# A change to a kernel

A Trainium2 kernel in Tile for eight cores. Each change is traced through the code before it is run; then its result is given, and at the end why.

## The inputs

From the reference program:

~~~python
D_MODEL = 1024
BATCH = 1
SEQ = 256
DEPTH = 2
GRID_W = 64
CTX_LEN = 256
EPS = 1e-6
GLA_HEADS = 4
GLA_DK = 64
GLA_DV = 128
GLA_GATE_RANK = 16
GLA_GATE_NORM = 16.0
GLA_CHUNK = 64
MLA_HEADS = 4
MLA_NOPE = 128
MLA_ROPE = 64
MLA_V = 128
MLA_Q_RANK = 256
MLA_KV_RANK = 128
MLA_SCALE = (MLA_NOPE + MLA_ROPE) ** -0.5
ROPE_BASE = 10000.0
Q_BLOCK = 128
GLA_QK_W = GLA_HEADS * GLA_DK
GLA_V_W = GLA_HEADS * GLA_DV
MLA_V_W = MLA_HEADS * MLA_V
D_MIX = GLA_V_W + MLA_V_W
IN_PARTS = (('gla_q', GLA_QK_W), ('gla_k', GLA_QK_W), ('gla_v', GLA_V_W),
            ('gla_gf', GLA_GATE_RANK), ('gla_gb', GLA_GATE_RANK), ('gla_r', GLA_V_W),
            ('mla_cq', MLA_Q_RANK), ('mla_ckv', MLA_KV_RANK), ('mla_kr', MLA_ROPE))
D_IN = sum(w for _, w in IN_PARTS)
ALL_PARTS = tuple(n for n, _ in IN_PARTS)
CTX_STATE_PARTS = ('gla_k', 'gla_v', 'gla_gf', 'gla_gb', 'mla_ckv', 'mla_kr')
D_FF_DENSE = 2816
N_EXPERTS = 8
TOP_K = 2
D_FF_EXPERT = 3584
N_MOE = DEPTH // 2
def setup_float32(seed: int = 0) -> dict:
    key = jax.random.key(0)
    ks = iter(jax.random.split(key, 32))
    nrm = lambda shape, scale: jax.random.normal(next(ks), shape, jnp.float32) * scale
    gain = lambda shape: 1.0 + 0.02 * jax.random.normal(next(ks), shape, jnp.float32)
    D = D_MODEL
    return {
        'x': nrm((BATCH, SEQ, D), 1.0),
        'c': nrm((BATCH, D), 1.0),
        'ctx': nrm((BATCH, CTX_LEN, D), 1.0),
        'c_ctx': nrm((D,), 1.0),
        'w_mod': nrm((DEPTH, D, 6 * D), 0.5 * D ** -0.5),
        'b_mod': nrm((DEPTH, 6 * D), 0.02),
        'ln1_g': gain((DEPTH, D)),
        'ln2_g': gain((DEPTH, D)),
        'w_in': nrm((DEPTH, D, D_IN), D ** -0.5),
        'w_gla_g2': nrm((DEPTH, 2, GLA_GATE_RANK, GLA_QK_W), GLA_GATE_RANK ** -0.5),
        'b_gla_g2': nrm((DEPTH, 2, GLA_QK_W), 0.1),
        'gla_norm_g': gain((DEPTH, GLA_DV)),
        'mla_q_norm_g': gain((DEPTH, MLA_Q_RANK)),
        'w_uq': nrm((DEPTH, MLA_Q_RANK, MLA_HEADS * (MLA_NOPE + MLA_ROPE)), MLA_Q_RANK ** -0.5),
        'mla_kv_norm_g': gain((DEPTH, MLA_KV_RANK)),
        'w_ukv': nrm((DEPTH, MLA_KV_RANK, MLA_HEADS * (MLA_NOPE + MLA_V)), MLA_KV_RANK ** -0.5),
        'w_out': nrm((DEPTH, D_MIX, D), D_MIX ** -0.5),
        'ffn_w_gate': nrm((N_DENSE, D, D_FF_DENSE), D ** -0.5),
        'ffn_w_up': nrm((N_DENSE, D, D_FF_DENSE), D ** -0.5),
        'ffn_w_down': nrm((N_DENSE, D_FF_DENSE, D), D_FF_DENSE ** -0.5),
        'router_w': nrm((N_MOE, D, N_EXPERTS), D ** -0.5),
        'exp_w_gate': nrm((N_MOE, N_EXPERTS, D, D_FF_EXPERT), D ** -0.5),
        'exp_w_up': nrm((N_MOE, N_EXPERTS, D, D_FF_EXPERT), D ** -0.5),
        'exp_w_down': nrm((N_MOE, N_EXPERTS, D_FF_EXPERT, D), D_FF_EXPERT ** -0.5),
        'final_norm_g': gain((D,)),
    }
def setup_float32(seed=0):
    import zlib
    import numpy as np
    out = dict(_drawn_inputs(seed))
    spreads = {}
    factors = {'ln1_g': 4.993,
     'ln2_g': 4.263,
     'b_gla_g2': 4.007,
     'gla_norm_g': 6.498,
     'mla_q_norm_g': 8.0,
     'mla_kv_norm_g': 8.0,
     'final_norm_g': 2.855}
    for name, (base, spread) in spreads.items():
        noise = np.random.default_rng([zlib.crc32(name.encode()), seed]).standard_normal(out[name].shape)
        drawn = base * np.exp(spread * noise) if base else spread * noise
        out[name] = jnp.asarray(drawn.astype(out[name].dtype))
    for name, factor in factors.items():
        out[name] = (out[name] * factor).astype(out[name].dtype)
    return out
def setup_inputs():
    return {k: jnp.asarray(v).astype(jnp.bfloat16) for k, v in setup_float32(0).items()}
~~~

## The kernel

This version passes the check below. Parts that the changes do not touch are left out, as marked.

~~~python
import ml_dtypes
import numpy as np
import concourse.bass as bass
from concourse import mybir
BF = mybir.dt.bfloat16
F16 = mybir.dt.float16
F32 = mybir.dt.float32
FR = mybir.dt.float32r
I32 = mybir.dt.int32
A = mybir.AluOpType
ACT = mybir.ActivationFunctionType
AX = mybir.AxisListType
# ... lines 13 to 16 left out
KB = 1024
# ... lines 18 to 34 left out
def const_tables():
# ... lines 36 to 62 left out
    cs = np.zeros((128, 512), np.float32)
# ... lines 64 to 67 left out
def kernel(tc, ins, outs):
    nc = tc.nc
    V, S, T, GP, SP = nc.vector, nc.scalar, nc.tensor, nc.gpsimd, nc.sync
# ... lines 71 to 75 left out
    with sp_cm as sp, ar_cm as ar, ps_cm as pp, tc.manual_schedule():
        def at(slot, shape, dt, name, off=0):
            return ar.tile(shape, dt, name=name, offset=slot * 8 * KB + off)
        def bank(dt=F32):
            return pp.tile([128, 512 if dt in (F32, FR) else 1024], dt, name="bank", tag="bank")
        def mm(out, lhsT, rhs, start, stop):
            return T.matmul(out, lhsT=lhsT, rhs=rhs, start=start, stop=stop)
        gate = [None]
        def dma(eng, out, in_):
            i = eng.dma_start(out=out, in_=in_)
            if gate[0] is not None:
                tc.add_manual_dep(i.ins, gate[0].ins.name, SYNC, reason="keep the DMA queue free for exchanges")
            return i
# ... lines 89 to 109 left out
        identb = sp.tile([128, 128], BF, name="identb")
        GP.memset(identb[:], 1.0)
        GP.affine_select(out=identb[:], in_=identb[:], pattern=[[-1, 128]], compare_op=A.is_equal, fill=0.0,
                         base=0, channel_multiplier=1)
        w0 = at(5, [128, 8, 512], FR, "w0")
# ... lines 115 to 126 left out
        epsc = sp.tile([128, 1], F32, name="epsc")
        V.memset(epsc[:], EPS)
        junkw = sp.tile([128, 512], BF, name="junkw")
        V.memset(junkw[:], 0.0)
        def warm(n):
            ps = bank()
            for i in range(n):
                mm(ps[:], junkw[:, 0:128], junkw[:], i == 0, i == n - 1)
# ... lines 135 to 152 left out
        def mod_sum(psv, ntile, o):
            sb = sp.tile([128, ntile, 2], F32, name=f"ms{ntile}")
# ... lines 155 to 158 left out
        with tc.collective(replica_groups=G, shared_outs=allrecv, sems=26) as cc:
            semi = iter(cc.sems)
            def send(dst, src, **kw):
                s = next(semi)
                n = cc.remote_dma_broadcast_einops(dst, src, remote_sem=s, **kw)
                return dst, s, n
            def recv(h):
                dst, s, n = h
                cc.wait_inc(s, n, acquire=[dst])
            ss = sp.tile([128, 4], F32, name="ss")
            rs = sp.tile([128, 4], F32, name="rs")
            rsh = sp.tile([128, 4], F16, name="rsh")
            rsl = sp.tile([128, 4], F32, name="rsl")
            dg = at(19, [128, 4, 2, 128], F16, "dg", off=4096)
# ... lines 173 to 179 left out
            def rstds(c):
                s2 = slice(2 * c, 2 * c + 2)
                S.activation(rs[:, s2], ss[:, s2], ACT.Ln, scale=1.0 / 1024, bias=epsc[:])
                S.activation(rs[:, s2], rs[:, s2], ACT.Exp, scale=-0.5)
                V.tensor_copy(rsh[:, s2], rs[:, s2])
                V.tensor_tensor(rsl[:, s2], rs[:, s2], rsh[:, s2], A.subtract)
# ... lines 186 to 190 left out
            m0i = mod_sum(psmv, 2, m0[:])
# ... lines 192 to 203 left out
            def load_win(l, dst, sel):
                v = ins["w_in"][l].rearrange("(k p) c -> p k c", p=128)
                for i in sel:
                    dma(SP, dst[:, :, dst_[i]:dst_[i] + wid[i]], v[:, :, bass.ds(offs[i], wid[i])])
            wi0 = at(15, [128, 8, 512], BF, "wi0")
# ... lines 209 to 221 left out
            cs = sp.tile([128, 512], F32, name="cs")
# ... lines 223 to 231 left out
            wout = [at(8, [128, 1024], BF, f"wout{l}", off=2048 * l) for l in range(2)]
            dma(SP, wout[0][:], ins["w_out"][0])
            wfg = at(9, [128, 8, 352], BF, "wfg")
            wfu = at(9, [128, 8, 352], BF, "wfu", off=5632)
            wfd = at(9, [128, 3, 1024], BF, "wfd", off=11264)
            actf = at(9, [128, 3, 512], F16, "actf", off=17408)
            dma(SP, wfg[:], ins["ffn_w_gate"][0].rearrange("(k p) c -> p k c", p=128))
            dma(SP, wfu[:], ins["ffn_w_up"][0].rearrange("(k p) c -> p k c", p=128))
            dma(SP, wfd[:, 0:2, :], ins["ffn_w_down"][0, 0:256].rearrange("(k p) c -> p k c", p=128))
            dma(SP, wfd[0:96, 2, :], ins["ffn_w_down"][0, 256:352])
# ... lines 242 to 272 stand in the diff
            vT = sp.tile([128, 144], F32, name="vT")
# ... lines 274 to 279 stand in the diff
            recv(hnd0)
            r0 = rc0[:].rearrange("p r t c -> p (r t) c")
            V.tensor_tensor(b1[0][:], r0[:, 0:8, :], bc2(vT1[:, 0:8], 8), A.add)
            tmpa = sp.tile([128, 8, 2], F32, name="tmpa")
            V.tensor_tensor(tmpa[:], r0[:, 8:16, :], bc2(vT1[:, 8:16], 8), A.add)
            V.scalar_tensor_tensor(a1[0][:], tmpa[:], 1.0, bc2(vT1[:, 96:104], 8), A.add, A.mult)
# ... lines 286 to 288 left out
            GP.tensor_copy(w0[:, :, 0:128], wi0[:, :, 0:128])
            GP.tensor_copy(w0[:, :, 384:448], wi0[:, :, 384:448])
            GP.tensor_copy(cst[:], cbt[:, 0:N_FR * 128])
            GP.tensor_copy(w0[:, :, 128:256], wi0[:, :, 128:256])
            wg2r = sp.tile([128, 2, 128], FR, name="wg2r")
            wkvr = sp.tile([128, 2, 256], FR, name="wkvr")
# ... lines 295 to 301 stand in the diff
                for k in range(2):
                    g = vT2[:, 10 + 2 * l + k:11 + 2 * l + k]
                    GP.tensor_scalar(wuqr[:, l, k, :], wuqb[:, l, k, 0:128], g, None, A.mult)
                    GP.tensor_scalar(wr2[:, l, k, 0:64], wuqb[:, l, k, 128:192], g, None, A.mult)
                    src = wuqb[:, l, k, 128:192].rearrange("p (h a d) -> p h a d", h=2, a=2)
# ... lines 307 to 314 stand in the diff
                    for f in (f0, f0 + 1):
                        for t in range(2):
                            o = ps[:, (f - f0) * 256 + t * 128:(f - f0) * 256 + (t + 1) * 128]
                            xs = xt[:, 2 * c + t, f * 128:(f + 1) * 128]
                            mm(o, xs, dg[:, 2 * c + t, 0, :], True, False)
# ... lines 320 to 330 stand in the diff
            V.tensor_copy(identh[:], identb[:])
            c80 = sp.tile([128, 1], F32, name="c80")
            V.memset(c80[:], 80.0)
            mixs = [sp.tile([128, 8, 64], F16, name="mix0"), sp.tile([128, 8, 32], F16, name="mix1")]
            mr = sp.tile([128, 10, 2], F32, name="mr")
            SC = 16
            def scr(i, nm, dt=F32, w=512):
                return ar.tile([128, w], dt, name=nm, offset=int(SC * 8 * KB + i * 2 * KB))
            def proj(ps, w, c, h, n, mid=None):
                for a_ in range(0, n, 256):
                    for k in range(8):
                        mm(ps[:, a_:a_ + 256], w[:, k, c:c + 128], h(k, a_, a_ + 256), k == 0, k == 7)
                    if mid is not None and a_ == 0:
                        mid()
            def mods(t0, t1, st):
                if "ps" not in st:
# ... lines 347 to 357 stand in the diff
                st = {"n": L}
                v4 = lambda t: t[:].rearrange("p (b d) -> p b d", d=128)
                n4 = lambda t: t[:, 0:nq].rearrange("p (b d) -> p b d", d=128)
                gF = scr(3, L + "gF", FR)
                gB = scr(4, L + "gB", FR)
                SS = scr(10, L + "SS", FR)
                ss3 = SS[:].rearrange("p (c d) -> p c d", d=128)
                ss3f = SS[:].bitcast(F32).rearrange("p (c d) -> p c d", d=128)
                cod = scr(0, L + "cod", FR)
                V.memset(cod[:].bitcast(F32), 1.0)
                GP.memset(gF[:].bitcast(F32), 0.0)
# ... lines 369 to 376 stand in the diff
                psB, psP = bank(), bank()
                def gates():
                    for b in range(4):
                        mm(psP[:, b * 128:(b + 1) * 128], cod[:, b * 128:(b + 1) * 128], wg2r[:, l, :], True, True)
                proj(psB, w, 0, h, 512, gates)
# ... lines 382 to 402 left out
                kh = scr(8, L + "kh", FR)
                V.tensor_tensor(kh[:], psk[:], e3[:], A.mult)
                ps2, psV, psq, psk2 = bank(), bank(), bank(), bank()
                for b in range(4):
                    c = slice(b * 128, (b + 1) * 128)
                    mm(ps2[:, c], v4(gF)[:, b, :], cb(C_TF), True, False)
# ... lines 409 to 418 stand in the diff
                x1 = scr(2, L + "x1")
                V.tensor_tensor(n4(x1), n4(ps2), hb_[:, 0:nb].unsqueeze(2).to_broadcast([128, nb, 128]), A.subtract)
                V.tensor_scalar(x1[:, 0:nq], x1[:, 0:nq], 640.0, -640.0, A.min, A.max)
                mm(psq[:, 0:nq], cb(C_EQ), qk[:, 0:nq], True, True)
                mm(psk2[:, 0:nq], cb(C_EK), qk[:, 0:nq], True, True)
# ... lines 424 to 434 left out
                V.tensor_tensor(qh[:, 0:nq], psq[:, 0:nq], e2[:, 0:nq], A.mult)
                V.tensor_tensor(qt[:, 0:nq], psq[:, 0:nq], eq[:, 0:nq], A.mult)
                V.tensor_tensor(kt[:, 0:nq], psk2[:, 0:nq], ek[:, 0:nq], A.mult)
                psD = bank()
                proj(psD, w, 256, h, nq)
                lr = scr(15, L + "lr")
# ... lines 441 to 448 stand in the diff
                    mm(pf[:, c], kt[0:64, c], qt[0:64, c], True, True)
# ... lines 450 to 455 stand in the diff
                    f, fn, b, bn = seqf[i], seqf[i + 1], seqb[i], seqb[i + 1]
                    V.scalar_tensor_tensor(ss3[0:64, fn, :], ss3f[0:64, f, :], e2[0:64, f * 128 + 127:f * 128 + 128],
                                           kvc(f)[0:64, :], A.mult, A.add)
                    V.scalar_tensor_tensor(ss3[64:128, bn, :], ss3f[64:128, b, :], e2[64:128, b * 128:b * 128 + 1],
                                           kvc(b)[64:128, :], A.mult, A.add)
                amf = scr(7, L + "amf", FR)
# ... lines 462 to 466 left out
                for b in range(nb):
                    c = slice(b * 128, (b + 1) * 128)
                    mm(po[:, c], ss3[:, b, :], qh[:, c], True, False)
                    mm(po[:, c], v4(vv)[:, b, :], amf[:, c], False, False)
                    mm(po[:, c], v4(vv)[:, b, :], amb[:, c], False, True)
# ... lines 472 to 490 stand in the diff
                    V.tensor_tensor(mv[:, c], t3(rg), t3(ln_), A.mult)
            def mla(l, h, w, nq):
                L = f"m{l}"
                nblk = nq // 128
# ... lines 495 to 501 stand in the diff
                psA, psB, psC0, psS = bank(), bank(), bank(), bank()
                proj(psA, w, 0, h, 512)
                sqk = scr(0, L + "sqk", FR)
                S.activation(sqk[:], psA[:], ACT.Square)
                proj(psB, w, 384, h, 512, lambda: mm(psS[:], ones, sqk[:], True, True))
                rk = scr(1, L + "rk")
                S.activation(rk[:], psS[:], ACT.Ln, scale=1.0 / 128, bias=epsc[:])
                S.activation(rk[:], rk[:], ACT.Exp, scale=-0.5)
                ckn = scr(2, L + "ckn", FR)
                V.tensor_tensor(ckn[:], psA[:], rk[:], A.mult)
                krs = scr(3, L + "krs", FR)
                V.tensor_copy(krs[:], psB[:])
                psK, psKn = bank(), bank()
# ... lines 515 to 525 stand in the diff
                sq1 = scr(11, L + "sqq1", FR)
                V.tensor_copy(cq0[:, 0:nq], psC0[:, 0:nq])
                S.activation(sq0[:, 0:nq], psC0[:, 0:nq], ACT.Square)
                psC1, psVv, psK2 = bank(), bank(), bank()
                def vals():
# ... lines 531 to 543 stand in the diff
                    mm(psQn[:, 0:nq], wuqr[:, l, j, :], cq[j][:, 0:nq], j == 0, j == 1)
                for j in range(2):
                    mm(psQr[:, 0:nq], wr2[:, l, j, :], cq[j][:, 0:nq], j == 0, j == 1)
                Qn = scr(13, L + "Qn", FR)
                S.copy(Qn[:, 0:nq], psQn[:, 0:nq])
                Q2 = scr(14, L + "Q2", FR)
                V.tensor_tensor(Q2[:, 0:nq], psQr[:, 0:nq], cs[:, 0:nq], A.mult)
                psq = bank()
                for b in range(nblk):
                    for j in range(2):
                        mm(psq[:, 2 * b:2 * b + 2], sqq[j][:, b * 128:(b + 1) * 128], ones[:, 0:2], j == 0, j == 1)
                rq = scr(12, L + "rq", F32, w=8)
# ... lines 556 to 563 stand in the diff
                    q = slice(b * 128, (b + 1) * 128)
                    p = bank()
                    n = 512 - k0(b)
                    mm(p[:, 0:n], Qn[:, q], Kn[:, k0(b):512], True, False)
                    mm(p[:, 0:n], Q2[:, q], K2[:, k0(b):512], False, True)
                    sc[b] = p
                def rowmax(b):
                    n = 512 - k0(b)
# ... lines 572 to 578 stand in the diff
                def norm(b):
# ... lines 580 to 594 stand in the diff
                def pv(b):
                    c = b // 2
                    if c not in psO:
                        psO[c] = bank()
                    q = slice((b % 2) * 128, (b % 2) * 128 + 128)
                    nkb = (512 - k0(b)) // 128
                    for j in range(nkb):
# ... lines 602 to 624 stand in the diff
                    norm(3)
# ... lines 626 to 631 stand in the diff
                with cmp.Else():
# ... lines 633 to 648 stand in the diff
                r = sp.tile([128, nt], F32, name=nm + "rstd", tag="nrstd")
                S.activation(r[:], ps[:, 0:nt], ACT.Ln, scale=1.0 / 1024, bias=epsc[:])
                S.activation(r[:], r[:], ACT.Exp, scale=-0.5)
                return r
            def modulate(out, x, r, nt, a, b, nm, after=None):
                c = nt // 32
                xa = sp.tile([128, 8, nt], F32, name=nm + "xa", tag="nxa")
                for i, fs in enumerate(HALF):
                    V.tensor_tensor(x4(xa[:, fs, :]), x4(x[:, fs, :]), bch(a, fs, c), A.mult)
                last = None
                for i, fs in enumerate(HALF):
                    V.tensor_tensor(xa[:, fs, :], xa[:, fs, :], r[:].unsqueeze(1).to_broadcast([128, 4, nt]), A.mult)
                    last = V.tensor_tensor(x4(out[:, fs, :]), x4(xa[:, fs, :]), bch(b, fs, c), A.add)
# ... lines 662 to 666 left out
            def out_proj(l, nt, after):
                hs_ = []
                last = None
                mx = mixs[l][:].rearrange("p s t -> p (s t)")
                n = 8 * nt
                for p in range(4):
                    pt = scr(4 + p, f"op{l}_{p}", F16, w=2 * n)
                    for f2 in range(2):
                        f = 2 * p + f2
                        pd = bank()
                        mm(pd[:, 0:n], wout[l][:, f * 128:(f + 1) * 128], mx, True, True)
                        last = (S.copy if f2 == 0 else V.tensor_copy)(pt[:, f2 * n:(f2 + 1) * n], pd[:, 0:n])
                    hs_.append(send(rc1[l][p][:], pt[:].rearrange("p (f s c) -> p f s c", f=2, s=8),
                                    rearrange="R p f S c -> S p R f c"))
# ... lines 681 to 701 stand in the diff
            for f in range(8):
                T.transpose(psx[:, f * 64:(f + 1) * 64], xo[:, f * 128:(f + 1) * 128], identb[0:64, 0:64])
            V.tensor_copy(xres[:].rearrange("p f t -> p (f t)"), psx[:, 0:512])
            warm(3)
# ... lines 706 to 721 left out
            h2 = sp.tile([128, 8, 64], F16, name="h2s0", tag="hsend")
            r = gated_norm(x1, op, mod[0, 2], 64, "n2_0")
            S.preload_act_table_set("silu_and_others")
# ... lines 725 to 731 stand in the diff
                            vT1[:, 48:96].rearrange("p (r t) -> p r t", t=6).unsqueeze(3)
                            .to_broadcast([128, 8, 6, 2]), A.add)
            for p in range(6):
                mod[1, p] = mtile[:, 32 + p * 8:40 + p * 8, :]
            a1[1] = gain(1, 1, 104, "a1_1")
            a2[1] = gain(1, 4, 120, "a2_1")
            b1[1] = mod[1, 0]
# ... lines 739 to 746 stand in the diff
            pg0 = bank()
# ... lines 748 to 767 left out
            lastc = None
            for p in range(4):
                pt = scr(4 + p, f"part{p}", F16, w=1024)
                for f2 in range(2):
                    f = 2 * p + f2
# ... lines 773 to 776 left out
                    lastc = (S.copy if f2 == 0 else V.tensor_copy)(pt[:, f2 * 512:(f2 + 1) * 512], pd[:])
# ... lines 778 to 785 stand in the diff
            h1 = sp.tile([128, 8, 64], F16, name="h1s", tag="hsend")
# ... lines 787 to 796 stand in the diff
            recv(hs_[0])
# ... lines 798 to 805 stand in the diff
            op = gather_sum(hop, rc1[1], 32)
            r = gated_norm(x3, op, g1[1], 32, "r2")
            hb = sp.tile([128, 8, 32], BF, name="hb")
            hf = sp.tile([128, 8, 32], F32, name="hf")
            warm(4)
            modulate(hf, x3, r, 32, a2[1], b2[1], "n2_1")
# ... lines 812 to 814 left out
            tm = at(16, [16, 2, 1024], BF, "tm", off=22 * KB)
# ... lines 816 to 828 left out
            S.activation(dd[:, :, 0:1], dd[:, :, 0:1], ACT.Exp)
            for j in range(2):
# ... lines 831 to 842 stand in the diff
            V.tensor_tensor(w12[:, :, 1:2], w12[:, :, 0:1], dd[:, :, 0:1], A.mult)
# ... lines 844 to 848 left out
            V.tensor_tensor(cmb[:, :, 0, :], cmb[:, :, 0, :], cmb[:, :, 1, :], A.max)
# ... lines 850 to 861 stand in the diff
                return ar.tile(shape, dt, name=nm, offset=MS * 8 * KB + off)
# ... lines 863 to 865 left out
            V.tensor_scalar(msk[:].unsqueeze(2), tmc[:, :, bass.ds(pid, 1)], 0.0, None, A.is_gt)
# ... lines 867 to 873 left out
            cnt = sp.tile([128, 1], I32, name="cnt")
# ... lines 875 to 885 left out
            def dmm(out, lhsT, rhs, start, stop):
                return T.matmul(out.shape_from_register(sr), lhsT=lhsT, rhs=rhs.shape_from_register(sr), start=start,
                                stop=stop)
            recv(htm)
            hs = msc(2 * KB, [128, 8, 256], BF, "hs")
            for f in range(0, 8, 2):
                ps = eb[f // 2]
                for f2 in range(2):
                    for j in range(2):
                        dmm(ps[:, f2 * 256:(f2 + 1) * 256], tmr[:, j, (f + f2) * 128:(f + f2 + 1) * 128], sel[:, j, :],
                            j == 0, j == 1)
                (S.copy if f % 4 else V.tensor_copy)(hs[:, f:f + 2, :].rearrange("p f c -> p (f c)"), ps[:])
            V.tensor_copy(cw[:].unsqueeze(2), tmc[:, :, bass.ds(pid, 1)])
            V.tensor_tensor(cw[:].unsqueeze(2), cw[:].unsqueeze(2), tmc[:, :, bass.ds(pid + 8, 1)], A.add)
# ... lines 900 to 906 stand in the diff
                    pg, pu = eb[nb_ % 5], eb[(nb_ + 1) % 5]
                    nb_ += 2
                    for z in range(2):
                        c = (2 * q + z) * 128
                        for k in range(8):
                            dmm(pg[:, z * 256:(z + 1) * 256], etile["g", i][:, k, c:c + 128], hs[:, k, :], k == 0, k == 7)
                    for z in range(2):
                        c = (2 * q + z) * 128
                        for k in range(8):
                            dmm(pu[:, z * 256:(z + 1) * 256], etile["u", i][:, k, c:c + 128], hs[:, k, :], k == 0, k == 7)
                    sgm = msc(21 * KB + (q % 2) * 2 * KB, [128, 512], F32, f"sgm{i}_{q}")
# ... lines 918 to 926 stand in the diff
            for j in range(2):
                for ct in range(2):
                    T.transpose(pw[:, ct * 256 + j * 128:ct * 256 + (j + 1) * 128], selw[:, j, ct * 128:(ct + 1) * 128],
                                identb[:])
# ... lines 931 to 933 left out
            def down(p):
                py = eb[(nb_ + p) % 5]
# ... lines 936 to 943 stand in the diff
                pys[p] = yst
            def scatter(p):
                yst = pys[p]
                pt = bank(BF)
                for f2 in range(2):
# ... lines 949 to 960 left out
                hp.append(send(rc7[p][:].rearrange("p r f (j c) -> p r f j c", j=2), zv,
                               rearrange="R p f j S c -> S p R f j c"))
            down(0)
            for p in range(1, 4):
# ... lines 965 to 984 stand in the diff
            for j in range(2):
                recv(hos[j])
                (SP if j else S).dma_start(out=ov[j], in_=outall[:, j, :])
~~~

## The check

Each version is built for the chip and then run in the instruction-level simulator with its race detector on. The run must end, and the outputs must be finite and agree with the reference within bounds. A version can fail by a data race, a semaphore race, a deadlock, NaN or inf, wrong values, a read of memory that it has not written, or a refusal by the build. The simulator fills memory that was never written with NaN and refuses most reads of bytes that still belong to an earlier tile. Tile gives a tile its slot at its first write; tiles of one tag take their slots in the order in which the code first writes them, while other ready work may be reordered; a deadlock over slots is found when the kernel is built.

## Change 1, to the kernel above

~~~diff
--- before.py
+++ after.py
@@ -242,31 +242,35 @@
             gv = ins["exp_w_gate"][0, 0].rearrange("(k p) f -> p k f", p=128)
             uv = ins["exp_w_up"][0, 0].rearrange("(k p) f -> p k f", p=128)
             dv = ins["exp_w_down"][0, 0].rearrange("(k p) f -> p k f", p=128)
-            order = [x for i in range(7) for x in (("g", i), ("u", i))] + [("d", i) for i in range(7)]
-            slots = [3, 4, 5, 6, 0, 1, 2, 7, 9, 10, 11, 12, 13, 14, 15, 8, 3, 4, 5, 6, 0]
+            slots = [3, 4, 5, 6, 0, 1, 2, 7, 9, 10, 11, 12, 13, 14, 15, 8, 3, 4, 5, 6, 0, 1]
+            pieces = []
+            for n in range(22):
+                if n < 14:
+                    kind, i = "gu"[n % 2], n // 2
+                    src = (gv if kind == "g" else uv)[:, :, i * 512:(i + 1) * 512]
+                    shape = [128, 8, 512]
+                else:
+                    kind, i = "d", n - 14
+                    k0_, k1_ = (0, 16) if i % 2 == 0 else (16, 28)
+                    src = dv[:, k0_:k1_, (i // 2) * 256:(i // 2 + 1) * 256]
+                    shape = [128, k1_ - k0_, 256]
+                h = shape[1] // 2
+                pieces.append((n, kind, i, shape, src[:, 0:h, :], slice(0, h)))
+                pieces.append((n, kind, i, shape, src[:, h:, :], slice(h, shape[1])))
             etile = {}
-            def load_expert(n, g=None):
-                kind, i = order[n]
+            done = [0]
+            def load_pieces(cnt, g=None):
                 gate[0] = g
-                if kind == "d":
-                    t = at(slots[n], [128, 4, 1024], BF, f"ed{i}")
-                    src = dv[:, i * 4:(i + 1) * 4, :]
-                else:
-                    t = at(slots[n], [128, 8, 512], BF, f"e{kind}{i}")
-                    src = (gv if kind == "g" else uv)[:, :, i * 512:(i + 1) * 512]
-                etile[kind, i] = t
-                h = t.shape[1] // 2
-                dma(SP, t[:, 0:h, :], src[:, 0:h, :])
-                dma(SP, t[:, h:, :], src[:, h:, :])
+                for n, kind, i, shape, src, sl in pieces[done[0]:done[0] + cnt]:
+                    if (kind, i) not in etile:
+                        etile[kind, i] = at(slots[n], shape, BF, f"e{kind}{i}")
+                    dma(SP, etile[kind, i][:, sl, :], src)
+                done[0] += cnt
             rstds(0)
             for t in range(2):
                 V.tensor_scalar(dg[:, t, 0, :], identb[:], rs[:, t:t + 1], None, A.mult)
                 V.tensor_scalar(dg[:, t, 1, :], identb[:], rsl[:, t:t + 1], None, A.mult)
             squares(1)
-            rstds(1)
-            for t in range(2, 4):
-                S.activation(dg[:, t, 0, :], identb[:], ACT.Copy, scale=rs[:, t:t + 1])
-                S.activation(dg[:, t, 1, :], identb[:], ACT.Copy, scale=rsl[:, t:t + 1])
             psv1 = bank(BF)
             T.transpose(psv1[:, 0:128], vr1[:], identb[:])
             T.transpose(psv1[:, 128:144], vr2[0:16, :], identb[0:16, 0:16])
@@ -274,6 +278,10 @@
             V.tensor_copy(vT[:], psv1[:, 0:144])
             vT1, vT2 = vT[:, 0:128], vT[:, 128:144]
             bc2 = lambda ap, n: ap.unsqueeze(2).to_broadcast([128, n, 2])
+            rstds(1)
+            for t in range(2, 4):
+                S.activation(dg[:, t, 0, :], identb[:], ACT.Copy, scale=rs[:, t:t + 1])
+                V.tensor_scalar(dg[:, t, 1, :], identb[:], rsl[:, t:t + 1], None, A.mult)
             a1, b1 = [None, None], [None, None]
             b1[0] = sp.tile([128, 8, 2], F32, name="b1_0")
             a1[0] = sp.tile([128, 8, 2], F32, name="a1_0")
@@ -295,7 +303,7 @@
             wuqr = sp.tile([128, 2, 2, 128], FR, name="wuqr")
             wr2 = sp.tile([128, 2, 2, 128], FR, name="wr2")
             GP.tensor_copy(wg2r[:], wg2b[:])
-            conv_last = lambda: GP.tensor_copy(w0[:, :, 256:384], wi0[:, :, 256:384])
+            GP.tensor_copy(w0[:, :, 256:384], wi0[:, :, 256:384])
             def fold_kv(l):
                 GP.tensor_scalar(wkvr[:, l, :], wukvb[:, l, :], vT2[:, 14 + l:15 + l], None, A.mult)
             def fold_q(l):
@@ -307,8 +315,13 @@
                     dst = wr2[:, l, k, 64:128].rearrange("p (h a d) -> p h a d", h=2, a=2)
                     GP.tensor_scalar(dst[:, :, 0, :], src[:, :, 1, :], g, -1.0, A.mult, A.mult)
                     GP.tensor_scalar(dst[:, :, 1, :], src[:, :, 0, :], g, None, A.mult)
+            gate[0] = m0i
+            wi1 = at(15, [128, 8, 512], BF, "wi1")
+            load_win(1, wi1, [0, 1, 2, 3, 4])
+            dma(SP, wout[1][:], ins["w_out"][1])
+            rtb = sp.tile([128, 8, 8], BF, name="rtb")
+            dma(SP, rtb[:], ins["router_w"][0].rearrange("(k p) e -> p k e", p=128))
             h0 = at(3, [128, 8, 512], FR, "h0")
-            warm(6)
             for c in range(2):
                 for f0 in range(0, 8, 2):
                     ps = bank()
@@ -320,11 +333,11 @@
                             mm(o, xs, dg[:, 2 * c + t, 1, :], False, True)
                     for f in (f0, f0 + 1):
                         src = ps[:, (f - f0) * 256:(f - f0 + 1) * 256]
-                        if c == 0:
-                            V.tensor_scalar(h0[:, f, 0:256], src, a1[0][:, f, 0:1], b1[0][:, f, 0:1], A.mult, A.add)
+                        dst = h0[:, f, c * 256:(c + 1) * 256]
+                        if (f // 2) % 2 == 0:
+                            V.tensor_scalar(dst, src, a1[0][:, f, c:c + 1], b1[0][:, f, c:c + 1], A.mult, A.add)
                         else:
-                            S.activation(h0[:, f, 256:512], src, ACT.Identity, scale=a1[0][:, f, 1:2],
-                                         bias=b1[0][:, f, 1:2])
+                            S.activation(dst, src, ACT.Identity, scale=a1[0][:, f, c:c + 1], bias=b1[0][:, f, c:c + 1])
             ones = cb(C_ONE)
             onesb = cbf(C_ONE)
             identh = sp.tile([128, 128], F16, name="identh")
@@ -347,11 +360,12 @@
                     st["ps"] = bank()
                 psv = st["ps"][:, 0:40].rearrange("p (t c) -> p t c", c=4)
                 mod_mm(psv, wmr, t0, t1)
-                if t1 == 10:
-                    sb = scr(0, st["n"] + "mrs", F32, w=20)
-                    sbv = sb[:].rearrange("p (t c) -> p t c", c=2)
-                    V.tensor_copy(sbv, psv[:, :, 2:4])
-                    V.tensor_tensor(mr[:], psv[:, :, 0:2], sbv, A.add)
+            def mods_sum(st):
+                psv = st["ps"][:, 0:40].rearrange("p (t c) -> p t c", c=4)
+                sb = scr(0, st["n"] + "mrs", F32, w=20)
+                sbv = sb[:].rearrange("p (t c) -> p t c", c=2)
+                V.tensor_copy(sbv, psv[:, :, 2:4])
+                V.tensor_tensor(mr[:], psv[:, :, 0:2], sbv, A.add)
             def gla(l, h, w, nq):
                 L = f"g{l}"
                 nb = nq // 128
@@ -369,8 +383,6 @@
                 GP.memset(gB[:].bitcast(F32), 0.0)
                 GP.memset(ss3f[0:64, 2, :], 0.0)
                 GP.memset(ss3f[64:128, 3, :], 0.0)
-                if l == 0:
-                    conv_last()
                 psA = bank()
                 proj(psA, w, 384, h, 512)
                 S.copy(cod[0:32, :], psA[0:32, :])
@@ -409,10 +421,10 @@
                     mm(ps2[:, c], v4(gB)[:, b, :], cb(C_TB), False, True)
                 for b in range(4):
                     mm(psV[:, b * 128:(b + 1) * 128], vt[:, b * 128:(b + 1) * 128], cb(C_I), True, True)
+                e2 = scr(6, L + "e2")
+                S.activation(e2[:], ps2[:], ACT.Exp, scale=1.0 / 16)
                 vv = scr(9, L + "vv", FR)
                 S.copy(vv[:], psV[:])
-                e2 = scr(6, L + "e2")
-                S.activation(e2[:], ps2[:], ACT.Exp, scale=1.0 / 16)
                 hb_ = scr(11, L + "half", F32, w=8)
                 V.tensor_scalar(hb_[0:64, 0:nb], n4(ps2)[0:64, :, 127], 0.5, None, A.mult)
                 V.tensor_scalar(hb_[64:128, 0:nb], n4(ps2)[64:128, :, 0], 0.5, None, A.mult)
@@ -441,8 +453,10 @@
                 S.activation(lr[:, 0:nq], psD[:, 0:nq], ACT.Relu, bias=c80[:])
                 S.activation(lr[:, 0:nq], lr[:, 0:nq], ACT.Exp, scale=-1.0, bias=c80[:])
                 S.activation(lr[:, 0:nq], lr[:, 0:nq], ACT.Ln, bias=1.0)
+                S.activation(lr[:, 0:nq], lr[:, 0:nq], ACT.Exp, scale=-1.0)
                 rg = scr(16, L + "rg")
                 S.activation(rg[:, 0:nq], psD[:, 0:nq], ACT.Copy, scale=vT2[:, 8 + l:9 + l])
+                GP.tensor_tensor(rg[:, 0:nq], rg[:, 0:nq], lr[:, 0:nq], A.mult)
                 pf, pb = bank(), bank()
                 for b in range(nb):
                     c = slice(b * 128, (b + 1) * 128)
@@ -450,6 +464,10 @@
                 for b in range(nb):
                     c = slice(b * 128, (b + 1) * 128)
                     mm(pb[:, c], kt[64:128, c], qt[64:128, c], True, True)
+                if l == 0:
+                    mods(0, 10, st)
+                else:
+                    warm(3)
                 seqf = [2, 3, 0, 1]
                 seqb = [3, 2, 1, 0]
                 for i in range(3):
@@ -472,19 +490,14 @@
                 sq = scr(5, L + "sq", FR)
                 S.activation(sq[:, 0:nq], po[:, 0:nq], ACT.Square)
                 V.tensor_tensor(rg[:, 0:nq], po[:, 0:nq], rg[:, 0:nq], A.mult)
-                if l == 0:
-                    mods(0, 5, st)
-                else:
-                    warm(2)
                 psR = bank()
                 mm(psR[:, 0:nq], ones, sq[:, 0:nq], True, True)
                 if l == 0:
-                    mods(5, 10, st)
-                warm(5)
+                    mods_sum(st)
+                warm(8)
                 ln_ = scr(2, L + "ln")
                 S.activation(ln_[:, 0:nq], psR[:, 0:nq], ACT.Ln, scale=1.0 / 128, bias=epsc[:])
-                V.scalar_tensor_tensor(ln_[:, 0:nq], ln_[:, 0:nq], 0.5, lr[:, 0:nq], A.mult, A.add)
-                S.activation(ln_[:, 0:nq], ln_[:, 0:nq], ACT.Exp, scale=-1.0)
+                S.activation(ln_[:, 0:nq], ln_[:, 0:nq], ACT.Exp, scale=-0.5)
                 mv = mixs[l][:].rearrange("p s (c i) -> p c s i", i=32)
                 for c in range(nq // 256):
                     t3 = lambda t: t[:, c * 256:(c + 1) * 256].rearrange("p (s i) -> p s i", i=32)
@@ -495,7 +508,6 @@
                 st = {"n": L}
                 if l == 0:
                     fold_kv(0)
-                    conv_last()
                     fold_q(0)
                     fold_kv(1)
                     fold_q(1)
@@ -515,11 +527,7 @@
                 def keys():
                     mm(psKn[:], wkvr[:, l, 0:128], ckn[:], True, True)
                     mm(psK[:], cb(C_ROT), krs[:], True, True)
-                proj(psC0, w, 128, h, nq, keys)
-                Kn = scr(6, L + "Kn", FR)
-                S.copy(Kn[:], psKn[:])
-                kx = scr(4, L + "kx", FR)
-                V.tensor_tensor(kx[:], psK[:], cs[:], A.mult)
+                proj(psC0, w, 128, h, nq)
                 cq0 = scr(8, L + "cq0", FR)
                 sq0 = scr(10, L + "sqq0", FR)
                 cq1 = scr(9, L + "cq1", FR)
@@ -531,13 +539,22 @@
                     for b in range(4):
                         mm(psVv[:, b * 128:(b + 1) * 128], ckn[:, b * 128:(b + 1) * 128], wkvr[:, l, 128:256], True, True)
                     mm(psK2[:], cb(C_D), kx[:], True, True)
-                proj(psC1, w, 256, h, nq, vals)
+                if nq > 256:
+                    proj(psC1, w, 256, h, nq, keys)
+                else:
+                    proj(psC1, w, 256, h, nq)
+                    keys()
+                Kn = scr(6, L + "Kn", FR)
+                S.copy(Kn[:], psKn[:])
+                kx = scr(4, L + "kx", FR)
+                V.tensor_tensor(kx[:], psK[:], cs[:], A.mult)
+                V.tensor_copy(cq1[:, 0:nq], psC1[:, 0:nq])
+                S.activation(sq1[:, 0:nq], psC1[:, 0:nq], ACT.Square)
+                vals()
                 K2 = scr(5, L + "K2", FR)
-                S.copy(K2[:], psK2[:])
                 Vt = scr(7, L + "Vt", F16)
                 S.copy(Vt[:], psVv[:])
-                V.tensor_copy(cq1[:, 0:nq], psC1[:, 0:nq])
-                S.activation(sq1[:, 0:nq], psC1[:, 0:nq], ACT.Square)
+                S.copy(K2[:], psK2[:])
                 cq, sqq = [cq0, cq1], [sq0, sq1]
                 psQn, psQr = bank(), bank()
                 for j in range(2):
@@ -556,8 +573,6 @@
                 S.activation(rq[:, 0:2 * nblk], psq[:, 0:2 * nblk], ACT.Ln, scale=1.0 / 256, bias=epsc[:])
                 S.activation(rq[:, 0:2 * nblk], rq[:, 0:2 * nblk], ACT.Exp, scale=-0.5)
                 V.tensor_scalar(rq[:, 0:2 * nblk], rq[:, 0:2 * nblk], SCALE, None, A.mult)
-                if l == 0:
-                    mods(0, 5, st)
                 sc, mxs, Ps = {}, {}, {}
                 k0 = lambda b: 0 if b < 2 else 256
                 def score(b):
@@ -572,7 +587,7 @@
                     mx = sp.tile([128, 4], F32, name=L + f"mx{b}", tag=f"mx{b}")
                     V.reduce_max(mx[:, 0:1], sc[b][:, 0:n], axis=AX.X)
                     V.tensor_scalar(mx[:, 1:2], mx[:, 0:1], rq[:, 2 * b:2 * b + 1], -1.0, A.mult, A.mult)
-                    P = scr(15 + (b % 2) / 2, L + f"P{b}", F16)
+                    P = scr([15, 15.5, 0, 0.5][b], L + f"P{b}", F16)
                     S.activation(P[:, 0:n], sc[b][:, 0:n], ACT.Exp, scale=rq[:, 2 * b:2 * b + 1], bias=mx[:, 1:2],
                                  accum_out=mx[:, 2:3])
                     mxs[b], Ps[b] = mx, P
@@ -580,15 +595,18 @@
                     n = 512 - k0(b)
                     mx, P = mxs[b], Ps[b]
                     V.reciprocal(mx[:, 3:4], mx[:, 2:3])
-                    V.tensor_scalar(P[:, 0:n], P[:, 0:n], mx[:, 3:4], None, A.mult)
+                    dn = scr([3, 3.25, 3.5, 3.75][b], L + f"dn{b}", F16, w=128)
+                    V.tensor_scalar(dn[:], identh[:], mx[:, 3:4], None, A.mult)
+                    dns[b] = dn
+                dns = {}
                 pT = {}
                 def trans(b):
-                    psT = bank(F16)
+                    psT = bank()
                     nkb = (512 - k0(b)) // 128
                     for j in range(nkb):
-                        T.transpose(psT[:, j * 128:(j + 1) * 128], Ps[b][:, j * 128:(j + 1) * 128], identh[:])
-                    PT = scr(16 + (b % 2) / 2, L + f"PT{b}", F16)
-                    V.tensor_copy(PT[:, 0:nkb * 128], psT[:, 0:nkb * 128])
+                        mm(psT[:, j * 128:(j + 1) * 128], Ps[b][:, j * 128:(j + 1) * 128], dns[b][:], True, True)
+                    PT = scr([16, 16.5, 1, 1.5][b], L + f"PT{b}", F16)
+                    (V.tensor_copy if b == 3 else S.copy)(PT[:, 0:nkb * 128], psT[:, 0:nkb * 128])
                     pT[b] = PT
                 psO = {}
                 mv = mixs[l][:].rearrange("p s (c i) -> p c s i", i=32)
@@ -602,23 +620,25 @@
                         vb = k0(b) // 128 + j
                         mm(psO[c][:, q], Vt[:, vb * 128:(vb + 1) * 128], pT[b][:, j * 128:(j + 1) * 128], j == 0, j == nkb - 1)
                     if b % 2:
-                        S.copy(mv[:, c], psO[c][:, 0:256].rearrange("p (s i) -> p s i", i=32))
+                        (S.copy if c else V.tensor_copy)(mv[:, c], psO[c][:, 0:256].rearrange("p (s i) -> p s i", i=32))
                 for b in range(nblk):
                     score(b)
+                if l == 0:
+                    mods(0, 10, st)
                 rowmax(0)
                 rowmax(1)
-                norm(0)
-                if l == 0:
-                    mods(5, 10, st)
-                trans(0)
-                norm(1)
                 if nblk > 2:
                     rowmax(2)
+                norm(0)
+                if nblk > 2:
+                    rowmax(3)
+                norm(1)
+                trans(0)
                 trans(1)
+                if nblk > 2:
+                    norm(2)
                 pv(0)
                 if nblk > 2:
-                    rowmax(3)
-                    norm(2)
                     trans(2)
                 pv(1)
                 if nblk > 2:
@@ -626,6 +646,9 @@
                     trans(3)
                     pv(2)
                     pv(3)
+                if l == 0:
+                    mods_sum(st)
+                warm(6)
             def mixing(l, h, w, nq):
                 with tc.If(pid < 4) as cmp:
                     gla(l, h, w, nq)
@@ -633,16 +656,20 @@
                     mla(l, h, w, nq)
             x4 = lambda t: t.rearrange("p f (c i) -> p f c i", i=32)
             def bch(ap, fs, c):
-                return ap[:, fs, 0:c].unsqueeze(3).to_broadcast([128, 4, c, 32])
+                return ap[:, fs, 0:c].unsqueeze(3).to_broadcast([128, fs.stop - fs.start, c, 32])
             HALF = [slice(0, 4), slice(4, 8)]
-            def gated_norm(x, pss, g, nt, nm):
+            QUART = [slice(2 * i, 2 * i + 2) for i in range(4)]
+            def gated_add(x, pss, g, nt, nm):
                 c = nt // 32
                 t = sp.tile([128, 8, nt], F32, name=nm + "t", tag="nxa")
                 sq = sp.tile([128, 8, nt], BF, name=nm + "sq", tag="nsq")
-                for i, fs in enumerate(HALF):
+                for i, fs in enumerate(QUART):
                     V.tensor_tensor(x4(t[:, fs, :]), x4(pss[i]), bch(g, fs, c), A.mult)
                     V.tensor_tensor(x[:, fs, :], x[:, fs, :], t[:, fs, :], A.add)
                     S.activation(sq[:, fs, :], x[:, fs, :], ACT.Square)
+                return sq
+            def gated_norm(x, pss, g, nt, nm):
+                sq = gated_add(x, pss, g, nt, nm)
                 ps = bank()
                 for f in range(8):
                     mm(ps[:, 0:nt], onesb, sq[:, f, :], f == 0, f == 7)
@@ -681,21 +708,17 @@
                 after(last)
                 return hs_
             def gather_sum(hs_, rc, nt):
-                pss = [bank(), bank()]
-                px = [p[:, 0:4 * nt].rearrange("p (f t) -> p f t", t=nt) for p in pss]
+                px = []
                 for p in range(4):
+                    ps = bank()
+                    px.append(ps[:, 0:2 * nt].rearrange("p (f t) -> p f t", t=nt))
                     recv(hs_[p])
                     for r_ in range(8):
-                        mm(px[p // 2][:, 2 * (p % 2):2 * (p % 2) + 2, :], identh[:], rc[p][:, r_, :, :], r_ == 0, r_ == 7)
+                        mm(px[p], identh[:], rc[p][:, r_, :, :], r_ == 0, r_ == 7)
                 return px
             def after_op0(last):
-                gate[0] = last
-                GP.memset(wi1[:, :, 448:512], 0.0)
-                load_win(1, wi1, [0, 1, 2, 3, 4])
-                dma(SP, wout[1][:], ins["w_out"][1])
-                dma(SP, rtb[:], ins["router_w"][0].rearrange("(k p) e -> p k e", p=128))
-            rtb = sp.tile([128, 8, 8], BF, name="rtb")
-            wi1 = at(15, [128, 8, 512], BF, "wi1")
+                load_pieces(3, last)
+            GP.memset(wi1[:, :, 448:512], 0.0)
             hop = out_proj(0, 64, after_op0)
             xres = sp.tile([128, 8, 64], F32, name="xres0")
             psx = bank(BF)
@@ -725,7 +748,7 @@
             hs_ = []
             def send_h2(i, fs):
                 hs_.append(send(h2all[:, i], h2[:, fs, :], repeat="R p f c -> S p R f c"))
-            warm(10)
+            warm(18)
             last = modulate(h2, x1, r, 64, a2[0], mod[0, 3], "n2_0", send_h2)
             d = mtile[:, 32:80, :]
             V.tensor_tensor(d.rearrange("p (r t) c -> p r t c", t=6), rcm[:, :, 4:10, :],
@@ -739,8 +762,7 @@
             b2 = [mod[0, 3], mod[1, 3]]
             g1 = [mod[0, 2], mod[1, 2]]
             g2 = [mod[0, 5], mod[1, 5]]
-            for n in range(0, 4):
-                load_expert(n, last)
+            load_pieces(9, last)
             MT = [128, 128, 96]
             h2k = lambda k: h2all[:, k // 4, :, k % 4, :]
             recv(hs_[0])
@@ -778,8 +800,7 @@
                 hp.append(send(rc3[p][:], pt[:].rearrange("p (f s c) -> p f s c", f=2, s=8),
                                rearrange="R p f S c -> S p R f c"))
                 if p == 3:
-                    load_expert(4, lastc)
-                    load_expert(5, lastc)
+                    load_pieces(3, lastc)
             px = gather_sum(hp, rc3, 64)
             x2 = x1
             r = gated_norm(x2, px, g2[0], 64, "r1")
@@ -787,10 +808,9 @@
             hs_ = []
             def send_h1(i, fs):
                 hs_.append(send(hall[:, i], h1[:, fs, :], repeat="R p f c -> S p R f c"))
-            warm(10)
+            warm(20)
             last = modulate(h1, x2, r, 64, a1[1], b1[1], "n1_1", send_h1)
-            for n in range(6, 11):
-                load_expert(n, last)
+            load_pieces(10, last)
             def hx(k, a, b):
                 c, r0_, r1_ = a // 256, (a % 256) // 32, (a % 256) // 32 + (b - a) // 32
                 return hall[:, k // 4, r0_:r1_, k % 4, c * 32:(c + 1) * 32]
@@ -798,8 +818,7 @@
             recv(hs_[1])
             mixing(1, hx, wi1, 256)
             def after_op1(last):
-                for n in range(11, 13):
-                    load_expert(n, last)
+                load_pieces(4, last)
             hop = out_proj(1, 32, after_op1)
             warm(4)
             x3 = x2[:, :, 0:32]
@@ -831,12 +850,12 @@
                 pst = bank(BF)
                 for f in range(8):
                     T.transpose(pst[0:16, f * 128:(f + 1) * 128], hb[:, f, j * 16:(j + 1) * 16], identb[:])
-                if j == 0:
-                    S.copy(tm[:, 0, :], pst[0:16, :])
-                else:
-                    V.tensor_copy(tm[:, 1, 0:512], pst[0:16, 0:512])
-                    S.copy(tm[:, 1, 512:1024], pst[0:16, 512:1024])
+                S.copy(tm[:, j, 512:1024], pst[0:16, 512:1024])
+                V.tensor_copy(tm[:, j, 0:512], pst[0:16, 0:512])
             htm = send(tmr[:], tm[:], repeat="R p j c -> S (R p) j c")
+            eb = [bank() for _ in range(5)]
+            for t in eb[0:3]:
+                S.activation(t[:], junkw[:], ACT.Copy)
             S.preload_act_table_set("silu_and_others")
             V.tensor_scalar(dd[:, :, 1:2], dd[:, :, 0:1], 1.0, None, A.add)
             V.reciprocal(w12[:, :, 0:1], dd[:, :, 1:2])
@@ -850,12 +869,10 @@
             V.tensor_copy(tc_[:, :, 0:8], cmb[:, :, 0, :])
             tml = V.tensor_tensor(tc_[:, :, 8:16], cmb[:, :, 0, :], tc_[:, :, 0:8], A.subtract)
             htc = send(tmc[:], tc_[:], repeat="R p j c -> S (R p) j c")
-            for n in range(13, 16):
-                load_expert(n, tml)
-            eb = [bank() for _ in range(5)]
-            for t in eb:
+            load_pieces(32 - done[0], tml)
+            for t in eb[3:5]:
                 V.memset(t[:], 0.0)
-            warm(8)
+            warm(12)
             recv(htc)
             MS = 16
             def msc(off, shape, dt, nm):
@@ -900,7 +917,6 @@
             for j in range(2):
                 V.tensor_scalar(selw[:, j, :], iota, pos[:, j:j + 1], cw[:, j:j + 1], A.is_equal, A.mult)
             am = msc(6 * KB, [128, 28, 256], BF, "am")
-            nxt = 16
             nb_ = 0
             for i in range(7):
                 for q in range(2):
@@ -918,9 +934,7 @@
                     S.activation(sgm[:], pg[:], ACT.Silu)
                     V.tensor_tensor(am[:, i * 4 + 2 * q:i * 4 + 2 * q + 2, :].rearrange("p a c -> p (a c)"), pu[:],
                                     sgm[:], A.mult)
-                while nxt < 21 and nxt - 16 < 2 * (i + 1):
-                    load_expert(nxt)
-                    nxt += 1
+                load_pieces(min(4, 44 - done[0]))
             S.preload_act_table_set("natural_log_exp_and_others")
             swt = msc(20 * KB, [128, 2, 256], BF, "swt")
             pw = bank(BF)
@@ -936,8 +950,8 @@
                 for f2 in range(2):
                     f = 2 * p + f2
                     for k in range(28):
-                        dmm(py[:, f2 * 256:(f2 + 1) * 256], etile["d", k // 4][:, k % 4, f * 128:(f + 1) * 128], am[:, k, :],
-                            k == 0, k == 27)
+                        dmm(py[:, f2 * 256:(f2 + 1) * 256], etile["d", 2 * p + k // 16][:, k % 16, f2 * 128:(f2 + 1) * 128],
+                            am[:, k, :], k == 0, k == 27)
                 yst = msc((25 + p % 2) * KB, [128, 2, 256], BF, f"yst{p}")
                 S.copy(yst[:, 0, :], py[:, 0:256])
                 V.tensor_copy(yst[:, 1, :], py[:, 256:512])
@@ -965,20 +979,26 @@
                 down(p)
                 scatter(p - 1)
             scatter(3)
+            warm(6)
             px4 = gather_sum(hp, rc7, 32)
-            r = gated_norm(x3, px4, g2[1], 32, "r3")
-            xa = sp.tile([128, 8, 32], F32, name="xfa", tag="nxa")
-            V.tensor_tensor(xa[:], x3, vT2[:, 0:8].unsqueeze(2).to_broadcast([128, 8, 32]), A.mult)
+            sq = gated_add(x3, px4, g2[1], 32, "r3")
+            psf = bank()
+            for j in range(2):
+                for f in range(8):
+                    mm(psf[0:16, j:j + 1], sq[:, f, j * 16:(j + 1) * 16], onesb[:, 0:1], f == 0, f == 7)
+            rf = sp.tile([16, 2], F32, name="rf")
+            S.activation(rf[:], psf[0:16, 0:2], ACT.Ln, scale=1.0 / 1024, bias=epsc[0:16, :])
+            S.activation(rf[:], rf[:], ACT.Exp, scale=-0.5)
             xb = sp.tile([128, 8, 32], BF, name="xb")
-            V.tensor_tensor(xb[:], xa[:], r[:].unsqueeze(1).to_broadcast([128, 8, 32]), A.mult)
+            V.tensor_tensor(xb[:], x3, vT2[:, 0:8].unsqueeze(2).to_broadcast([128, 8, 32]), A.mult)
             ot = at(16, [16, 2, 1024], BF, "ot")
             hos = []
             for j in range(2):
                 pst = bank(BF)
                 for f in range(8):
                     T.transpose(pst[0:16, f * 128:(f + 1) * 128], xb[:, f, j * 16:(j + 1) * 16], identb[:])
-                S.copy(ot[:, j, 0:512], pst[0:16, 0:512])
-                V.tensor_copy(ot[:, j, 512:1024], pst[0:16, 512:1024])
+                S.activation(ot[:, j, 0:512], pst[0:16, 0:512], ACT.Copy, scale=rf[:, j:j + 1])
+                V.tensor_scalar(ot[:, j, 512:1024], pst[0:16, 512:1024], rf[:, j:j + 1], None, A.mult)
                 hos.append(send(outall[:, j], ot[:, j], repeat="R p c -> S (R p) c"))
             ov = outs[0][0].rearrange("(r j p) d -> j r p d", j=2, p=16)
             gate[0] = None
~~~

### Trace

1. Hunks in order.
- Expert loading becomes 44 half-tile pieces. `slots` gains a 22nd entry, and down weights become `[128,16,256]` or `[128,12,256]`.
- `rstds(1)` and `dg` for t=2,3 move later; one of each pair goes to Vector.
- `conv_last` becomes an immediate GpSimd copy. `wi1`, `wout[1]` and `rtb` load before `h0`.
- `h0` evacuation alternates engines by f pair.
- `mods` is split into matmuls and `mods_sum`.
- gla: the sigmoid is formed early and multiplied into `rg`.
- mla: `keys`/`vals` move; normalisation goes into a diagonal `dn`; P, PT and `dn` take scratch 0, 1 and 3.
- `gated_add` works in quarters, and `gather_sum` takes four banks instead of two.
- `tm` copies split evenly; `eb[0:3]` is initialised earlier, by Scalar.
- Down matmul indices change; the final norm becomes a per-token `rf`.

2. Piece counts. The calls take 3, 9, 3, 10 and 4, which makes 29; then `32 - done[0]` = 3, reaching 32. In the expert loop `min(4, 44 - done[0])` gives 4, 4, 4, then 0 for i = 3..6, so 44 pieces are loaded and none is missed. Before i=0 pieces 0..31 are n=0..15, which includes all 14 gate/up tiles.

3. Does a late piece overwrite weights still to be read?
- After i=0: n=16,17 into slots 3,4, which held g0,u0 (n=0,1).
- After i=1: n=18,19 into slots 5,6, which held g1,u1.
- After i=2: n=20,21 into slots 0,1, which held g2,u2 (n=4,5).

Each previous owner's matmuls precede the load in the code, so Tile makes the DMA wait. Sizes are 16·256·2 = 8192 bytes and 12·256·2 = 6144, within 8 KB.

4. Down indices. Tile i holds rows 0–15 or 16–27 and columns `(i // 2) * 256` onward. `down(p)` reads `etile["d", 2 * p + k // 16][:, k % 16, f2 * 128:...]`. For p=0, k=0 this is tile 0 row 0. For p=1, k=15 it is tile 2 row 15. For p=3, k=27 it is tile 7 row 11, the last of 12. The columns are p·256+f2·128, which is f·128. This agrees.

5. Earlier loads against earlier owners. n=0 and half of n=1 go to slots 3,4 after `out_proj(0)`; `h0` (16 KB) has been read by then. n=2,3 take `w0`'s slots 5,6 after mixing 0. n=8..10 take slots 9–11, whose FFN tiles end at 17408+3072 = 20480 bytes and are finished before `h1`. n=14 starts in slot 15 after `out_proj(1)`, past `wi1`'s last read. n=15 reaches slot 8 after `tml`, past `wout[1]`. Slots 0, 1, 2, 7, 12, 13 and 14 are now loaded earlier than before (slots 12 and half of 13 before mixing 1). Their previous owners are in left-out lines, so this stays an unseen risk.

6. `wi1` over `wi0`, both slot 15. The columns of `wi0` read are 0:128, 384:448, 128:256 and now `GP.tensor_copy(w0[:, :, 256:384], wi0[:, :, 256:384])`, all traced before `wi1`'s load. The copies span 0:448, and `GP.memset(wi1[:, :, 448:512], 0.0)` now follows the load. Does it erase loaded columns? `load_win` writes `dst_[i]:dst_[i]+wid[i]`, whose values are left out; the 448 columns that `wi0` converts put the loaded range below 448. The question closes on those copies, and the memset precedes mixing 1.

7. `h0` and `dg`. `vT` is written before `a1`, `b1` need it. `rs`, `rsl` halves 2,3 are written by `rstds(1)` before the `dg` lines. Both f of one `ps` share `(f // 2) % 2`, so one engine reads each bank, and `a1[0][:, f, c:c + 1]` selects the same column as before for both c.

8. gla arithmetic. Previously exp(−(0.5·ln v + lr)) with lr = ln(1+e^−r). Now lr becomes exp(−lr), the sigmoid; `rg` carries it and `ln_` is exp(−0.5·ln v). The product is equal. The smallest sigmoid is about e^−80, a normal fp32. The GpSimd multiply touches only SBUF tiles `rg`, `lr`. `e2` before `vv` swaps independent operations.

9. mla order. `vals` reads `kx`, assigned before `vals()` is called. At nq=512, `keys` runs after psC1's first 256 columns; it needs `ckn` and `krs`, whose Vector writes come earlier. Nine tiles (psA, psB, psS, psC0, psC1, psKn, psK, psVv, psK2) are first written in that order; the ninth can take psA's bank, whose last reads are `sqk` and `ckn`. At nq=256 `keys()` follows the projection. No cycle.

10. mla normalisation. `mm(psT, Ps[b] block, dns[b])` gives out[k,q] = P[q,k]·r[q], the normalised transpose. r lies between 1/512 and about 1, safe in fp16; both operands are F16 and `psT` is F32, 512 columns at most. `dns` exists before `norm` is called. Block 3 has norm, trans and pv in order.

11. Scratch overlaps. `dn` tiles (256 bytes, 512 apart) lie over `krs`, whose last read is in `keys`. P2, P3 lie over `sqk`, read by psS; PT2, PT3 over `rk`, read by `ckn`. `mrs` at scratch 0 follows the last read of P2 in `trans(2)`. All are traced after the old reads.

12. Banks in attention, l=0: four scores, `st["ps"]`, two psT and psO[0] make eight. All `rowmax` calls, including 3, precede `trans(0)`, so the score banks release without needing a later instruction. In gla, pf, pb, the kv result, `st`, po and psR also fit. `mods(0, 10, st)` writes before `mods_sum` reads in both branches.

13. `gather_sum`. Four banks, each `[128,2,nt]`, match QUART and `bch`'s 2-wide shape. At the end `eb` is finished with after `down(3)`, so four px banks, psf and pst fit. `modulate` keeps HALF, for which `fs.stop - fs.start` is 4.

14. `eb[0:3]`: `S.activation(t[:], junkw[:], ACT.Copy)` writes fp32 zeros over all 512 columns; `eb[3:5]` is set before the first dmm. The `tm` halves cover 0:512 and 512:1024 for both j. Both engines read one bank there; Tile serialises such a pair, which the Trainium skill's PSUM page says hardware does not.

15. Final norm. `psf[0:16, j]` sums squares over features for 16 tokens. j=1's start clears the bank's written bits, but the PSUM page states that clears bits only, and j=0's group is complete, so column 0 keeps its sum. `rf[i,j]` matches row i of `ot[:, j]`. `epsc[0:16, :]` matches 16 partitions. `xb` without the rstd keeps the same relative rounding in bf16, and the per-row factor multiplies after the transpose.

16. Weighing. No printed line yields a fault. The riskiest printed new access is `wi1` over `wi0`, closed by the 256:384 copy being traced before the load. The residual risk is the hidden owners of slots 2, 7 and 12–14. The forecast is a pass.

Verdict before the run: it passes the check (chance of passing: 82 in 100).

### Result

The version passed the check.

## Why change 1 passed

A near version deadlocked:

~~~text
concourse.bass_interp.DeadlockException: Deadlock detected!
Tile wi1_245 (needed by I-246, InstDMACopy from kernel.py::85) is waiting for a slot of tag 'offset=122880 bytes=8192 bufs=1 align_bytes=32' of pool 'arena' (bufs=1); all of that tag's slots are held by wi0_211.
If the tiles on a line above must be live at the same time, raise bufs= for their tag or give some of them another tag.
If tiles on the same bytes must be live at the same time, give one of them other bytes, for example with offset= or a larger ring window.
Core 0, ins I-247, InstDMACopy from kernel.py::85 deadlocked waiting for instruction I-246, InstDMACopy from kernel.py::85 to start in instruction I-247
[cut]
~~~

From that version to this one:

~~~diff
--- before.py
+++ after.py
@@ -240,9 +240,4 @@
             dma(SP, wfd[:, 0:2, :], ins["ffn_w_down"][0, 0:256].rearrange("(k p) c -> p k c", p=128))
             dma(SP, wfd[0:96, 2, :], ins["ffn_w_down"][0, 256:352])
-            wi1 = at(15, [128, 8, 512], BF, "wi1")
-            load_win(1, wi1, [0, 1, 2, 3, 4])
-            dma(SP, wout[1][:], ins["w_out"][1])
-            rtb = sp.tile([128, 8, 8], BF, name="rtb")
-            dma(SP, rtb[:], ins["router_w"][0].rearrange("(k p) e -> p k e", p=128))
             gv = ins["exp_w_gate"][0, 0].rearrange("(k p) f -> p k f", p=128)
             uv = ins["exp_w_up"][0, 0].rearrange("(k p) f -> p k f", p=128)
@@ -309,5 +304,5 @@
             wr2 = sp.tile([128, 2, 2, 128], FR, name="wr2")
             GP.tensor_copy(wg2r[:], wg2b[:])
-            conv_last = lambda: GP.tensor_copy(w0[:, :, 256:384], wi0[:, :, 256:384])
+            GP.tensor_copy(w0[:, :, 256:384], wi0[:, :, 256:384])
             def fold_kv(l):
                 GP.tensor_scalar(wkvr[:, l, :], wukvb[:, l, :], vT2[:, 14 + l:15 + l], None, A.mult)
@@ -321,4 +316,10 @@
                     GP.tensor_scalar(dst[:, :, 0, :], src[:, :, 1, :], g, -1.0, A.mult, A.mult)
                     GP.tensor_scalar(dst[:, :, 1, :], src[:, :, 0, :], g, None, A.mult)
+            gate[0] = m0i
+            wi1 = at(15, [128, 8, 512], BF, "wi1")
+            load_win(1, wi1, [0, 1, 2, 3, 4])
+            dma(SP, wout[1][:], ins["w_out"][1])
+            rtb = sp.tile([128, 8, 8], BF, name="rtb")
+            dma(SP, rtb[:], ins["router_w"][0].rearrange("(k p) e -> p k e", p=128))
             h0 = at(3, [128, 8, 512], FR, "h0")
             for c in range(2):
@@ -383,6 +384,4 @@
                 GP.memset(ss3f[0:64, 2, :], 0.0)
                 GP.memset(ss3f[64:128, 3, :], 0.0)
-                if l == 0:
-                    conv_last()
                 psA = bank()
                 proj(psA, w, 384, h, 512)
@@ -510,5 +509,4 @@
                 if l == 0:
                     fold_kv(0)
-                    conv_last()
                     fold_q(0)
                     fold_kv(1)
~~~

The riskiest place is `wi1 = at(15, ...)`, which reuses the bytes of `wi0`: 15 * 8 * 1024 = 122880, the offset in the near version's message. `GP.tensor_copy(w0[:, :, 256:384], wi0[:, :, 256:384])` now stands, with the other three `wi0` copies, before `load_win(1, wi1, [0, 1, 2, 3, 4])`, so the old tile's printed readers come first.

In the near version the load stood right after the `wfd` loads. All four copies came later in the code, and `conv_last()` ran only inside the `tc.If(pid < 4)` arms. The message says I-246 waits for a slot of `bufs=1` held by `wi0_211`, and I-247, another `dma` call, waits for I-246 to start. The rule, from the message, is that one slot cannot pass to a new tile while the old one holds it. Likely the SP queue, stuck at I-246, could not reach the conditional whose arms held the last readers; the cut message does not show that part of the cycle.

Moving the load after the copies and taking the last copy out of the arms undoes both. The kernel before the change also called `conv_last()` inside the arms, but it loaded `wi1` in `after_op0`, after the mixing that holds those arms. Moving the load alone, with `conv_last()` kept in the arms, was not run.

The trace in hindsight. The forecast was right. Step 6 decided it: it quotes the 256:384 copy and notes that all four copies precede the load. It asked about overwritten bytes and not about a slot that is never released, but the same order answers both. The piece counts recount to 29, 32 and 44, and the copies span 0:448. Step 6 inferred the loaded width, since `wid` is left out. Step 5 left the earlier owners of slots 0, 1, 2, 7, 12, 13 and 14 open; step 16 repeats only 2, 7 and 12–14. The pass settles those doubts for the simulator, not for a chip.

To carry over. When a load into a single-slot arena offset is moved earlier, list every reader of the old tile there, including those inside conditional arms, and check that each precedes the new tile's first write in the code.
